# A change to a kernel

A Trainium2 kernel in Tile for eight cores. Each change is traced through the code before it is run; then its result is given, and at the end why.

## The inputs

From the reference program:

~~~python
D_MODEL = 1024
BATCH = 1
SEQ = 1024
DEPTH = 2
GRID_W = 64
CTX_LEN = 256
N_MIXERS = 2
MIXER_MLA = 0
MIXER_CONV = 1
N_A = (DEPTH + 1) // 2
N_B = DEPTH // 2
MLA_HEADS = 8
Q_LORA = 384
KV_LORA = 128
NOPE_DIM = 128
ROPE_DIM = 64
V_DIM = 128
QK_DIM = NOPE_DIM + ROPE_DIM
ROPE_THETA = 10000.0
Q_BLOCK = 128
CONV_WIDTH = 31
FFN_DIM = 2816
FFN_CONV_WIDTH = 3
EPS = 1e-6
kernel_name = "hybrid_mla_conformer_dit_block"
_drawn_inputs = setup_float32
def setup_float32(seed: int = 0) -> dict:
    key = jax.random.key(0)
    ks = iter(jax.random.split(key, 40))
    f32 = jnp.float32
    D = D_MODEL
    def nrm(shape, scale):
        return jax.random.normal(next(ks), shape, f32) * scale
    def gain(shape):
        return 1.0 + nrm(shape, 0.05)
    return {
        "x": nrm((BATCH, SEQ, D), 1.0),
        "c": nrm((BATCH, D), 1.0),
        "ctx": nrm((BATCH, CTX_LEN, D), 1.0),
        "c_ctx": nrm((D,), 1.0),
        "w_mod": nrm((DEPTH, D, 6 * D), 0.5 * D ** -0.5),
        "b_mod": nrm((DEPTH, 6 * D), 0.01),
        "g_pre_mix": gain((DEPTH, D)),
        "g_post_mix": gain((DEPTH, D)),
        "g_pre_ffn": gain((DEPTH, D)),
        "g_post_ffn": gain((DEPTH, D)),
        "mla_w_dqkv": nrm((N_A, D, Q_LORA + KV_LORA + ROPE_DIM), D ** -0.5),
        "mla_g_q": gain((N_A, Q_LORA)),
        "mla_w_uq": nrm((N_A, Q_LORA, MLA_HEADS * QK_DIM), Q_LORA ** -0.5),
        "mla_g_kv": gain((N_A, KV_LORA)),
        "mla_w_ukv": nrm((N_A, KV_LORA, MLA_HEADS * (NOPE_DIM + V_DIM)), KV_LORA ** -0.5),
        "mla_w_o": nrm((N_A, MLA_HEADS * V_DIM, D), (MLA_HEADS * V_DIM) ** -0.5),
        "cv_w_pw1": nrm((N_B, D, 2 * D), D ** -0.5),
        "cv_b_pw1": nrm((N_B, 2 * D), 0.01),
        "cv_w_dw": nrm((N_B, CONV_WIDTH, D), CONV_WIDTH ** -0.5),
        "cv_b_dw": nrm((N_B, D), 0.01),
        "cv_g_ln": gain((N_B, D)),
        "cv_b_ln": nrm((N_B, D), 0.01),
        "cv_w_pw2": nrm((N_B, D, D), D ** -0.5),
        "cv_b_pw2": nrm((N_B, D), 0.01),
        "ffn_w_up": nrm((DEPTH, D, 2 * FFN_DIM), D ** -0.5),
        "ffn_w_dw": nrm((DEPTH, FFN_CONV_WIDTH, 2 * FFN_DIM), FFN_CONV_WIDTH ** -0.5),
        "ffn_b_dw": nrm((DEPTH, 2 * FFN_DIM), 0.01),
        "ffn_w_down": nrm((DEPTH, FFN_DIM, D), FFN_DIM ** -0.5),
    }
def setup_float32(seed=0):
    import zlib
    import numpy as np
    out = dict(_drawn_inputs(seed))
    spreads = {}
    factors = {'g_pre_mix': 3.317,
     'g_post_mix': 2.821,
     'g_post_ffn': 2.79,
     'mla_g_q': 8.0,
     'mla_g_kv': 3.296,
     'cv_b_pw1': 30.586,
     'cv_b_dw': 22.934,
     'cv_g_ln': 3.549,
     'cv_b_ln': 38.613,
     'cv_b_pw2': 28.891,
     'ffn_b_dw': 8.0}
    for name, (base, spread) in spreads.items():
        noise = np.random.default_rng([zlib.crc32(name.encode()), seed]).standard_normal(out[name].shape)
        drawn = base * np.exp(spread * noise) if base else spread * noise
        out[name] = jnp.asarray(drawn.astype(out[name].dtype))
    for name, factor in factors.items():
        out[name] = (out[name] * factor).astype(out[name].dtype)
    return out
def setup_inputs():
    return {k: jnp.asarray(v).astype(jnp.bfloat16) for k, v in setup_float32(0).items()}
~~~

## The kernel

This version passes the check below. Parts that the changes do not touch are left out, as marked.

~~~python
import contextlib
import numpy as np
import concourse.bass as bass
import concourse.tile as tile
from concourse import mybir
from concourse.replica_groups import get_cc_xor_peer_info
F32 = mybir.dt.float32
BF = mybir.dt.bfloat16
AF = mybir.ActivationFunctionType
ALU = mybir.AluOpType
AX = mybir.AxisListType
GROUPS = [list(range(8))]
D = 1024
HALO = 2
W0 = 128 + 2 * HALO
CTXR = 32
XC = W0 + CTXR
QI = 8 * W0
NKEY = 1280
FF = 2816
FJ = 22
EPS = 1e-6
SM = float(1.0 / np.sqrt(192.0))
def input_shard_spec():
    return {"ctx": (None, ("core_a", "core_b", "hbm"), None)}
# ... lines 26 to 43 left out
def bc(ap, shape):
    return ap.to_broadcast(shape)
def kernel(tc, ins, outs):
    nc = tc.nc
    out = outs[0]
    act, vec, pool_e, pe, sp = nc.scalar, nc.vector, nc.gpsimd, nc.tensor, nc.sync
# ... lines 50 to 54 left out
    with es:
        es.enter_context(tc.manual_schedule())
        wst = es.enter_context(tc.tile_pool(name="wst", bufs=7, side="right"))
        cst = es.enter_context(tc.tile_pool(name="cst", bufs=1))
        trk = es.enter_context(tc.tile_pool(name="trk", bufs=1))
        tmp = es.enter_context(tc.tile_pool(name="tmp", bufs=3))
        es_att = contextlib.ExitStack()
        att = es_att.enter_context(tc.tile_pool(name="att", bufs=1, side="right"))
        atp = es.enter_context(tc.tile_pool(name="atp", bufs=1, reuse_waits="tile"))
        def ptile(tag="P"):
            return atp.tile([128, NKEY], BF, name=tag, tag=tag, bufs=4 if tag == "P" else 2)
        def pview(shape, tag="P"):
            n = int(np.prod(shape[1:]))
            names = "abcd"[:len(shape) - 1]
            pat = "p (%s) -> p %s" % (" ".join(names), " ".join(names))
            return ptile(tag)[:, 0:n].rearrange(pat, **dict(zip(names, shape[1:])))
        esq = contextlib.ExitStack()
        qsd = esq.enter_context(tc.tile_pool(name="qsd", bufs=1))
        pools = [wst]
        cnt = [0]
        NB = [7, 3]
        def wtile():
            n = cnt[0]
            cnt[0] += 1
            if len(pools) > 1 and n % 11 >= 7:
                return pools[1].tile([128, 4096], BF, name="w2", tag="w2")
            return wst.tile([128, 4096], BF, name="w", tag="w")
        x = ins["x"]
        LNE, SIL = "natural_log_exp_and_others", "silu_and_others"
        act.preload_act_table_set(LNE)
        identf = cst.tile([128, 128], F32, name="identf")
        ones_f = qsd.tile([128, 128], F32, name="ones_f")
        pool_e.memset(ones_f[:], 1.0)
        pool_e.affine_select(out=identf[:], in_=ones_f[:], pattern=[[1, 128]], compare_op=ALU.is_equal, fill=0.0, base=0, channel_multiplier=-1)
        cc = qsd.tile([16, 128], BF, name="cc")
        sp.dma_start(out=cc[0:8, :], in_=ins["c"].rearrange("o (j p) -> (o j) p", p=128))
        sp.dma_start(out=cc[8:16, :], in_=ins["c_ctx"].rearrange("(j p) -> j p", p=128))
        xo = qsd.tile([128, D], BF, name="xo")
        xh = qsd.tile([36, D], BF, name="xh")
# ... lines 94 to 99 left out
        v0 = qsd.tile([116, 128], BF, name="v0")
        pool_e.dma_start(out=v0[0:96, :], in_=ins["b_mod"].rearrange("l (j p) -> (l j) p", p=128))
# ... lines 102 to 105 left out
        tab = cst.tile([128, XC + 2], F32, name="tab")
        sp.dma_start(out=tab[:], in_=tab_d[bass.ds(pid_s, 1), :, :].rearrange("o p c -> (o p) c"))
        wdk = qsd.tile([128, 8, 192], BF, name="wdk")
        sp.dma_start(out=wdk[:], in_=ins["mla_w_dqkv"][0, :, 384:576].rearrange("(k p) n -> p k n", p=128))
        ident = cst.tile([128, 128], BF, name="ident")
        vec.tensor_copy(out=ident[:], in_=identf[:])
        ones = cst.tile([128, 128], BF, name="ones")
        vec.memset(ones[:], 1.0)
        epsb = cst.tile([128, 1], F32, name="epsb")
        vec.memset(epsb[:], EPS)
        seed = cst.tile([128, 2], BF, name="seed")
        for i, nb in enumerate((7, 1)):
            vec.tensor_copy(out=seed[:, i:i + 1], in_=ones[:, bass.ds((pid_v + nb) % 8, 1)])
        junk = cst.tile([128, 512], BF, name="junk")
        vec.memset(junk[:], 0.0)
        dupm = qsd.tile([128, 2, 64], BF, name="dupm")
        vec.tensor_tensor(out=dupm[:, 0, :], in0=ident[:, 0:64], in1=ident[:, 64:128], op=ALU.add)
        vec.tensor_copy(out=dupm[:, 1, :], in_=dupm[:, 0, :])
        def preload(name):
            act.preload_act_table_set(name)
        es_ps = contextlib.ExitStack()
        ps = es_ps.enter_context(tc.tile_pool(name="ps0", bufs=8, space=bass.MemoryType.PSUM))
        def mmt(shape, dt=F32, p=None):
            return (p or ps).tile(shape, dt, name="mm", tag="mm")
        def warm(n, p=None):
            w = mmt([128, 512], F32, p)
            for _ in range(n):
                pe.matmul(w[:], lhsT=ones[:], rhs=junk[:], start=True, stop=True)
        cps = mmt([128, 16], BF)
        pe.transpose(cps[:], cc[:], ident[0:16, 0:16])
        cth = qsd.tile([128, 16], F32, name="cth")
        act.activation(out=cth[:], in_=cps[:], func=AF.Exp, scale=-1.0)
        vec.tensor_scalar(out=cth[:], in0=cth[:], scalar1=1.0, scalar2=None, op0=ALU.add)
        vec.reciprocal(out=cth[:], in_=cth[:])
        c32 = qsd.tile([128, 16], F32, name="c32")
        vec.tensor_tensor(out=c32[:], in0=cth[:], in1=cps[:], op=ALU.mult)
        cT = att.tile([128, 8, 4], BF, name="cT")
        c32v = c32[:].rearrange("p (a k) -> p k a", a=2)
        vec.tensor_copy(out=cT[:, :, 0:2], in_=c32v)
        vec.tensor_tensor(out=cT[:, :, 2:4], in0=c32v, in1=cT[:, :, 0:2], op=ALU.subtract)
        xT = trk.tile([128, 8, XC], F32, name="xT")
        sqx = tmp.tile([128, 8, XC], BF, name="sqx", tag="sqy", bufs=1)
# ... lines 148 to 150 left out
        vec.tensor_copy(out=xT[:, :, 0:2], in_=p2[:, :, 0:2])
        vec.tensor_copy(out=xT[:, :, 130:XC], in_=p2[:, :, 2:36])
# ... lines 153 to 165 left out
        msA = qsd.tile([128, 2, 2], F32, name="msA")
        msA2 = qsd.tile([128, 2, 2], F32, name="msA2")
        vec.tensor_copy(out=msA2[:], in_=mps[:, :, 2:4])
        vec.tensor_tensor(out=msA[:], in0=mps[:, :, 0:2], in1=msA2[:], op=ALU.add)
        wdq = qsd.tile([128, 8, 384], BF, name="wdq")
        wukv = att.tile([128, 2048], BF, name="wukv")
        wuq = qsd.tile([128, 3, 1536], BF, name="wuq")
        mA = qsd.tile([128, 8, 4], F32, name="mA")
# ... lines 174 to 181 left out
        def rstd_from(ps_ap, n, wname, shape, dt=F32, bufs=4):
            r0 = tmp.tile(shape, F32, name=wname + "l", tag="rln", bufs=2)
            act.activation(out=r0[:], in_=ps_ap, func=AF.Ln, scale=1.0 / n, bias=epsb[:, 0:1])
            r = tmp.tile(shape, dt, name=wname, tag="rstd%s" % dt, bufs=bufs)
            act.activation(out=r[:], in_=r0[:], func=AF.Exp, scale=-0.5)
            return r
# ... lines 188 to 191 left out
        v0T = cst.tile([128, 116], F32, name="v0T")
        p = mmt([128, 116], BF)
        pe.transpose(p[:], v0[:], ident[0:116, 0:116])
        vec.tensor_copy(out=v0T[:], in_=p[:])
# ... lines 196 to 200 left out
        wkr = qsd.tile([128, 8, 128], BF, name="wkr")
        vec.tensor_copy(out=wkr[:, :, 0:64], in_=wdk[:, :, 128:192])
        for b, sb_ in [(0, 16), (16, 0), (32, 48), (48, 32)]:
            vec.tensor_copy(out=wkr[:, :, 64 + b:64 + b + 16], in_=wdk[:, :, 128 + sb_:128 + sb_ + 16])
        wqr = qsd.tile([128, 3, 8, 128], BF, name="wqr")
        wuq_h = wuq[:].rearrange("p k (h c) -> p k h c", h=8)
        mAc = cst.tile([128, 2, 16], F32, name="mAc")
# ... lines 208 to 210 left out
        def affine_A(g_ap, scale_ap, name):
            t = cst.tile([128, 8], F32, name=name)
            vec.scalar_tensor_tensor(out=t[:], in0=scale_ap, scalar=1.0, in1=g_ap, op0=ALU.add, op1=ALU.mult)
            return t
        A0 = affine_A(g_pre_mix(0), mAc[:, 0, 8:16], "A0")
        A0c = affine_A(g_pre_mix(0), mAc[:, 1, 8:16], "A0c")
        xn = tmp.tile([128, 8, XC], F32, name="xn", tag="sqy", bufs=1)
        h32 = trk.tile([128, 8, XC], F32, name="h32", tag="actT")
        hT = qsd.tile([128, 8, XC], BF, name="hT")
        hL = qsd.tile([128, 8, XC], BF, name="hL")
        cs = [128, 8, CTXR]
        vec.tensor_tensor(out=xn[:, :, W0:XC], in0=xT[:, :, W0:XC], in1=bc(rx[:, W0:XC].unsqueeze(1), cs), op=ALU.mult)
        pool_e.tensor_tensor(out=h32[:, :, W0:XC], in0=xn[:, :, W0:XC], in1=bc(A0c[:].unsqueeze(2), cs), op=ALU.mult)
        pool_e.tensor_tensor(out=h32[:, :, W0:XC], in0=h32[:, :, W0:XC], in1=bc(mAc[:, 1, 0:8].unsqueeze(2), cs), op=ALU.add)
        pool_e.tensor_copy(out=hT[:, :, W0:XC], in_=h32[:, :, W0:XC])
        pool_e.tensor_tensor(out=hL[:, :, W0:XC], in0=h32[:, :, W0:XC], in1=hT[:, :, W0:XC], op=ALU.subtract)
# ... lines 227 to 235 left out
        sx0 = trk.tile([128, XC], F32, name="sx0", tag="sx", bufs=2)
        vec.tensor_copy(out=sx0[:], in_=sps[:])
        KC = XC - HALO
# ... lines 239 to 247 left out
        sqk = tmp.tile([128, KC], BF, name="sqk", tag="sqk", bufs=1)
# ... lines 249 to 251 left out
        send = qsd.tile([128, 2, 160], BF, name="send")
        kr2 = tmp.tile([128, KC], BF, name="kr2", tag="kr2", bufs=1)
        vec.tensor_tensor(out=kr2[:], in0=krp[:], in1=tab[:, HALO:XC], op=ALU.mult)
# ... lines 255 to 257 left out
        vec.tensor_copy(out=send[:, 1, 0:128], in_=kd[:, 0:128])
        vec.tensor_copy(out=send[:, 1, 128:160], in_=kd[:, 130:162])
# ... lines 260 to 268 left out
        v1 = att.tile([96, 128], BF, name="v1")
# ... lines 270 to 274 left out
        v3 = att.tile([88, 4, 128], BF, name="v3")
        v4 = att.tile([128, 2, 128], BF, name="v4")
# ... lines 277 to 286 left out
        kv = att.tile([128, 2, 8, 160], BF, name="kv")
# ... lines 288 to 291 left out
        vec.tensor_copy(out=wqr[:, :, :, 0:64], in_=wuq_h[:, :, :, 128:192])
        for b, sb_ in [(0, 16), (16, 0), (32, 48), (48, 32)]:
            vec.tensor_copy(out=wqr[:, :, :, 64 + b:64 + b + 16], in_=wuq_h[:, :, :, 128 + sb_:128 + sb_ + 16])
        wukT = att.tile([128, 8, 128], BF, name="wukT")
        def wuk_transposes():
            for h4 in range(0, 8, 4):
                p = mmt([128, 4, 128], BF)
                for j in range(4):
                    h = h4 + j
                    pe.transpose(p[:, j, :], wukv[:, 256 * h:256 * h + 128], ident[:])
                act.activation(out=wukT[:, h4:h4 + 4, :], in_=p[:], func=AF.Copy)
        cqp = [mmt([128, W0]) for _ in range(3)]
        sqq = tmp.tile([128, 3, W0], BF, name="sqq", tag="sqq", bufs=1)
# ... lines 305 to 315 left out
        cqn = qsd.tile([128, 3, W0], BF, name="cqn")
        for m in range(3):
            vec.scalar_tensor_tensor(out=cqn[:, m, :], in0=cqp[m][:], scalar=gq[:, m:m + 1], in1=rq[:], op0=ALU.mult, op1=ALU.mult)
        qa = att.tile([128, QI], BF, name="qa")
        q2 = att.tile([128, QI], BF, name="q2")
        tabs = qsd.tile([128, W0], F32, name="tabs")
        vec.tensor_scalar(out=tabs[:], in0=tab[:, 0:W0], scalar1=SM, scalar2=None, op0=ALU.mult)
        def q_nope(h, pool=None):
            qp = mmt([128, W0], F32, pool)
            for k in range(3):
                pe.matmul(qp[:], lhsT=wuq[:, k, 192 * h:192 * h + 128], rhs=cqn[:, k, :], start=k == 0, stop=k == 2)
            qn = tmp.tile([128, W0], BF, name="qn", tag="qn")
            act.activation(out=qn[:], in_=qp[:], func=AF.Copy)
            ql = tmp.tile([128, W0], BF, name="ql", tag="ql")
            lo = lambda: vec.tensor_tensor(out=ql[:], in0=qp[:], in1=qn[:], op=ALU.subtract)
            if pool is None:
                lo()
                return h, qn, ql
            return (h, qn, ql), lo
        def q_rope(h, pool=None):
            rp = mmt([128, W0], F32, pool)
            for k in range(3):
                pe.matmul(rp[:], lhsT=wqr[:, k, h, :], rhs=cqn[:, k, :], start=k == 0, stop=k == 2)
            rot = lambda: vec.tensor_tensor(out=q2[:, W0 * h:W0 * (h + 1)], in0=rp[:], in1=tabs[:], op=ALU.mult)
            if pool is None:
                rot()
            return rot
        def q_absorb(h, hi, lo, pool=None):
            ap_ = mmt([128, W0], F32, pool)
            pe.matmul(ap_[:], lhsT=wukT[:, h, :], rhs=hi[:], start=True, stop=False)
            pe.matmul(ap_[:], lhsT=wukT[:, h, :], rhs=lo[:], start=False, stop=True)
            act.activation(out=qa[:, W0 * h:W0 * (h + 1)], in_=ap_[:], func=AF.Copy, scale=SM)
# ... lines 348 to 355 left out
        V = att.tile([128, 10, 128], BF, name="V")
        es_ps.close()
        def load_up(l, j2, wt=None):
            wt = wt or wtile()
            wv = wt[:].rearrange("p (k g n) -> p k g n", k=8, g=2)
            wu_d = ins["ffn_w_up"][l].rearrange("(k p) (g n) -> p k g n", p=128, g=2)
            for g in range(2):
                sp.dma_start(out=wv[:, :, g, :], in_=wu_d[:, :, g, 256 * j2:256 * (j2 + 1)])
            return wv
        es_ps = contextlib.ExitStack()
        psm = es_ps.enter_context(tc.tile_pool(name="psm", bufs=2, space=bass.MemoryType.PSUM, reuse_waits="tile"))
        es_sc = contextlib.ExitStack()
        psc = es_sc.enter_context(tc.tile_pool(name="psc", bufs=2, space=bass.MemoryType.PSUM, reuse_waits="tile"))
        oL = att.tile([128, QI], BF, name="oL")
        NT = (QI + 127) // 128
        def score_part(t, s, M, n0, n):
            pe.matmul(s[0:M, n0:n0 + n], lhsT=qa[:, 128 * t:128 * t + M], rhs=kvK[:, n0:n0 + n], start=True, stop=False)
            pe.matmul(s[0:M, n0:n0 + n], lhsT=q2[:, 128 * t:128 * t + M], rhs=kvR[:, n0:n0 + n], start=False, stop=True)
        def rowmax(s, M):
            nm = tmp.tile([128, 1], F32, name="nm", tag="nm")
            vec.tensor_reduce(out=nm[0:M, :], in_=s[0:M, 0:NKEY], axis=AX.X, op=ALU.max, negate=True)
            return nm
        def expo(s, M, nm):
            P = ptile()
            sm = tmp.tile([128, 1], F32, name="sm", tag="sm")
            act.activation(out=P[0:M, :], in_=s[0:M, 0:NKEY], func=AF.Exp, bias=nm[0:M, :], accum_out=sm[0:M, :])
            return P, M, sm
        def norm(P, M, sm):
            ri = tmp.tile([128, 1], F32, name="ri", tag="ri")
            vec.reciprocal(out=ri[0:M, :], in_=sm[0:M, :])
            vec.tensor_scalar(out=P[0:M, :], in0=P[0:M, :], scalar1=ri[0:M, :], scalar2=None, op0=ALU.mult)
        def pt_half(PT, P, M, half):
            p = mmt([128, 5, 128], BF, psm)
            t5 = 5 * half
            for j in range(5):
                pe.transpose(p[:, j, 0:M], P[0:M, 128 * (t5 + j):128 * (t5 + j + 1)], ident[0:M, 0:M])
            if half == 0:
                vec.tensor_copy(out=PT[:, t5:t5 + 5, 0:M], in_=p[:, :, 0:M])
            else:
                act.activation(out=PT[:, t5:t5 + 5, 0:M], in_=p[:, :, 0:M], func=AF.Copy)
        def pv2(t, PT, M):
            o = mmt([128, 128], F32, psm)
            for j in range(10):
                pe.matmul(o[:, 0:M], lhsT=V[:, j, :], rhs=PT[:, j, 0:M], start=j == 0, stop=j == 9)
            vec.tensor_copy(out=oL[:, 128 * t:128 * t + M], in_=o[:, 0:M])
        vT = cst.tile([128, 96], F32, name="vT")
        dwT = cst.tile([128, 4, 88], F32, name="dwT")
        cdT = cst.tile([128, 31 * 8], BF, name="cdT")
        mB = att.tile([128, 8, 10], F32, name="mB")
        msB = att.tile([128, 10], F32, name="msB")
# ... lines 406 to 419 left out
        def ex_V():
            for t5 in range(0, 10, 5):
                p = mmt([128, 5, 128], BF, psm)
                for j in range(5):
                    pe.transpose(p[:, j, :], kvK[:, 128 * (t5 + j):128 * (t5 + j + 1)], ident[:])
                if t5:
                    act.activation(out=V[:, t5:t5 + 5, :], in_=p[:], func=AF.Copy)
                else:
                    vec.tensor_copy(out=V[:, t5:t5 + 5, :], in_=p[:])
        def ex_v1():
            p = mmt([128, 96], BF, psm)
            pe.transpose(p[:], v1[:], ident[0:96, 0:96])
            act.activation(out=vT[:], in_=p[:], func=AF.Copy)
        def ex_v3():
            p = mmt([128, 4, 88], BF, psm)
            for i in range(4):
                pe.transpose(p[:, i, :], v3[:, i, :], ident[0:88, 0:88])
            act.activation(out=dwT[:], in_=p[:], func=AF.Copy)
        def ex_v4():
            p = mmt([128, 2, 128], BF, psm)
            pe.transpose(p[:, 0, :], v4[:, 0, :], ident[:])
            pe.transpose(p[:, 1, 0:120], v4[0:120, 1, :], ident[0:120, 0:120])
            act.activation(out=cdT[:, 0:128], in_=p[:, 0, :], func=AF.Copy)
            act.activation(out=cdT[:, 128:248], in_=p[:, 1, 0:120], func=AF.Copy)
# ... lines 444 to 447 left out
        b_dw = vT[:, 64:72]
# ... lines 449 to 453 left out
        oT = att.tile([128, 8, W0], BF, name="oT")
        def heads(hs, p):
            for n, h in enumerate(hs):
                pe.matmul(p[:, n, :], lhsT=wukv[:, 256 * h + 128:256 * h + 256], rhs=oL[:, W0 * h:W0 * (h + 1)], start=n == 0, stop=n == len(hs) - 1)
            dst = oT[:, hs[0]:hs[-1] + 1, :]
            if hs[0] == 0:
                vec.tensor_copy(out=dst, in_=p[:, 0:len(hs), :])
            else:
                act.activation(out=dst, in_=p[:, 0:len(hs), :], func=AF.Copy)
        def wo_part(k0, k1, ms):
            for k in range(k0, k1):
                for m in ms:
                    pe.matmul(yw[m // 3][:, m % 3, :], lhsT=wo[k // 4][:, (k % 4) * 1024 + 128 * m:(k % 4) * 1024 + 128 * (m + 1)], rhs=oT[:, k, :],
                              start=k == 0 and m % 3 == 0, stop=k == 7 and m in (2, 5, 7))
        ex_, pt_, qn_ = {}, {}, {}
        for i in range(NT + 4):
            M = min(128, QI - 128 * i)
            live, tr = i < NT, 0 <= i - 3 < NT
            s = psc.tile([128, 1536], F32, name="sc", tag="sc") if live else None
# ... lines 473 to 479 left out
            if tr:
                P, Mt, _ = ex_[i - 3]
                PT = pview([128, 10, 128], "PT")
# ... lines 483 to 500 left out
            if i == 4:
                esq.close()
                pools.append(es.enter_context(tc.tile_pool(name="wst2", bufs=4, reuse_waits="tile")))
# ... lines 504 to 507 left out
            if i == NT:
                es_sc.close()
                psw = es_ps.enter_context(tc.tile_pool(name="psw", bufs=6, space=bass.MemoryType.PSUM, reuse_waits="tile"))
# ... lines 511 to 520 left out
        late = es.enter_context(tc.tile_pool(name="late", bufs=1, reuse_waits="tile"))
        m0c = cst.tile([128, 32], F32, name="m0c")
        m1c = cst.tile([128, 48], F32, name="m1c")
        pool_e.tensor_tensor(out=m0c[:].rearrange("p (r j) -> p r j", r=8), in0=mB[:, :, 0:4], in1=bmT[:, 16:48].rearrange("p (r j) -> p r j", r=8), op=ALU.add)
        pool_e.tensor_tensor(out=m1c[:].rearrange("p (r j) -> p r j", r=8), in0=mB[:, :, 4:10], in1=bmT[:, 48:96].rearrange("p (r j) -> p r j", r=8), op=ALU.add)
        def mul8(a, b, name, n=8):
            t = cst.tile([128, n], F32, name=name)
            pool_e.tensor_tensor(out=t[:], in0=a, in1=b, op=ALU.mult)
            return t[:]
        def aff8(g_ap, scale_ap, name):
            t = cst.tile([128, 8], F32, name=name)
            pool_e.tensor_scalar(out=t[:], in0=scale_ap, scalar1=1.0, scalar2=None, op0=ALU.add)
            pool_e.tensor_tensor(out=t[:], in0=t[:], in1=g_ap, op=ALU.mult)
            return t[:]
        C0m = mul8(g_post_mix(0), m0c[:, 0:8], "C0m")
# ... lines 536 to 545 left out
        hb = cst.tile([128, 16], F32, name="hb")
        pool_e.tensor_scalar(out=hb[:], in0=b_pw1, scalar1=0.5, scalar2=None, op0=ALU.mult)
        deferred = []
        def run_deferred(n=1):
            for _ in range(n):
                if deferred:
                    deferred.pop(0)()
        xc = trk.tile([128, 2, 8, W0], BF, name="xc")
        GR = [(0, 3), (3, 6), (6, 8)]
        def chain(emit_y, groups, W, xin, sx, C, A, B, nxt=None, bias=None, edges=None, pool=None):
            st = mmt([128, 3, W], F32, pool or ps)
            sq = tmp.tile([128, 3, 8, W], BF, name="sqy", tag="sqy", bufs=1)
            xb, cy = xc[:, 0, :, 0:W], xc[:, 1, :, 0:W]
            def stats(*ms):
                for m in ms:
                    for i in range(3):
                        pe.matmul(st[:, i, :], lhsT=ones[:], rhs=sq[:, i, m, :], start=m == 0 and i == 0, stop=m == 7 and i == 2)
            def prods(m, n):
                vec.tensor_tensor(out=sq[:, 1:3, m:m + n, :], in0=bc(cy[:, m:m + n, :].unsqueeze(1), [128, 2, n, W]), in1=xc[:, :, m:m + n, 0:W], op=ALU.mult)
            for gi, ms in enumerate(groups):
                p = emit_y(ms)
                m0, n = ms[0], len(ms)
                def cys(on_act):
                    for m in ms:
                        if (m in (0, 3) if bias is None else m == 3) != on_act:
                            continue
                        pm, b = p[:, m - m0, :], bias and bias[1][:, m:m + 1]
                        if on_act:
                            act.activation(out=cy[:, m, :], in_=pm, func=AF.Identity if b else AF.Copy, scale=C[:, m:m + 1], **({"bias": b} if b else {}))
                        else:
                            vec.tensor_scalar(out=cy[:, m, :], in0=pm, scalar1=C[:, m:m + 1], scalar2=b, op0=ALU.mult, **({"op1": ALU.add} if b else {}))
                if bias is None:
                    act.activation(out=sq[:, 0, m0:m0 + n, :], in_=p, func=AF.Square)
                    cys(True)
                    cys(False)
                else:
                    cys(False)
                    cys(True)
                    for m in ms:
                        act.activation(out=sq[:, 0, m, :], in_=p[:, m - m0, :], func=AF.Square, bias=bias[0][:, m:m + 1])
                prods(m0, n)
                if gi >= 2:
                    stats(*groups[gi - 2])
            stats(*groups[-2])
            stats(*groups[-1])
            warm(13, pool or ps)
            lr = tmp.tile([128, W], F32, name="lr", tag="rln", bufs=2)
            act.activation(out=lr[:], in_=st[:, 0, :], func=AF.Ln, scale=1.0 / D, bias=epsb[:, 0:1])
            r = tmp.tile([128, W], F32, name="ry", tag="rstd%s" % F32, bufs=4)
            act.activation(out=r[:], in_=lr[:], func=AF.Exp, scale=-0.5)
            rb = tmp.tile([128, W], BF, name="rb", tag="rr", bufs=2)
            act.activation(out=rb[:], in_=lr[:], func=AF.Exp, scale=-0.5)
            sn = trk.tile([128, W], F32, name="sn", tag="sx", bufs=2)
            t1 = tmp.tile([128, 8, W], BF, name="ct1", tag="ct1", bufs=1)
            def scale_y(g):
                k0, k1 = GR[g]
                (pool_e if g == 2 else vec).tensor_tensor(out=t1[:, k0:k1, :], in0=cy[:, k0:k1, :], in1=bc(rb[:].unsqueeze(1), [128, k1 - k0, W]), op=ALU.mult)
            vec.tensor_tensor(out=sn[:], in0=st[:, 2, :], in1=r[:], op=ALU.mult)
            scale_y(0)
            vec.scalar_tensor_tensor(out=sn[:], in0=st[:, 1, :], scalar=2.0, in1=sn[:], op0=ALU.mult, op1=ALU.add)
            scale_y(1)
            vec.tensor_tensor(out=sn[:], in0=sn[:], in1=r[:], op=ALU.mult)
            scale_y(2)
            vec.tensor_tensor(out=sn[:], in0=sn[:], in1=sx, op=ALU.add)
            rxb = rstd_from(sn[:], D, "rxn", [128, W], BF, 2)
            for k0, k1 in GR:
                (pool_e if k0 == 6 else vec).tensor_tensor(out=t1[:, k0:k1, :], in0=t1[:, k0:k1, :], in1=xb[:, k0:k1, :], op=ALU.add)
            h = trk.tile([128, 8, W], BF, name="h", tag="h")
            masks = tab[:, XC:XC + 2]
            def scale_x(g):
                k0, k1 = GR[g]
                (pool_e if g == 2 else vec).tensor_tensor(out=t1[:, k0:k1, :], in0=t1[:, k0:k1, :], in1=bc(rxb[:].unsqueeze(1), [128, k1 - k0, W]), op=ALU.mult)
            def mask_h(g):
                if not edges:
                    return
                k0, k1 = GR[g]
                e0, e1 = edges
                hv = h[:, k0:k1, e0:e1 + 1:e1 - e0]
                vec.tensor_tensor(out=hv, in0=hv, in1=bc(masks.unsqueeze(1), [128, k1 - k0, 2]), op=ALU.mult)
            def add_b(k):
                if k in (1, 2, 5):
                    act.activation(out=h[:, k, :], in_=t1[:, k, :], func=AF.Identity, scale=A[:, k:k + 1], bias=B[:, k:k + 1])
                else:
                    (pool_e if k == 7 else vec).tensor_scalar(out=h[:, k, :], in0=t1[:, k, :], scalar1=A[:, k:k + 1], scalar2=B[:, k:k + 1], op0=ALU.mult, op1=ALU.add)
            scale_x(0)
            scale_x(1)
# ... lines 632 to 642 left out
            xo_ = trk.tile([128, 8, W], F32, name="xres", tag="xres", bufs=2)
            def f(k):
                tx = tmp.tile([128, 2, W], F32, name="tx", tag="tx", bufs=2)
                pool_e.tensor_tensor(out=tx[:], in0=cy[:, k:k + 2, :], in1=bc(r[:].unsqueeze(1), [128, 2, W]), op=ALU.mult)
                deferred.insert(0, lambda: pool_e.tensor_tensor(out=xo_[:, k:k + 2, :], in0=tx[:], in1=xin[:, k:k + 2, :], op=ALU.add))
# ... lines 648 to 653 left out
        def ffn_up(l, h, W, first, hooks={}):
            Wo = W - 2
            at = trk.tile([128, FJ, Wo], BF, name="actT", tag="actT")
            pend = None
            nxt2 = []
            def second():
                if nxt2:
                    t3, p, w2, t2, W_ = nxt2.pop(0)
                    vec.scalar_tensor_tensor(out=t3[:], in0=p[:, 2:W_], scalar=w2, in1=t2[:], op0=ALU.mult, op1=ALU.add)
            def finish(j, res):
                sg = tmp.tile([128, Wo], BF, name="sg", tag="sg", bufs=3)
                act.activation(out=sg[:], in_=res[0][:], func=AF.Silu)
                pool_e.tensor_tensor(out=at[:, j, :], in0=sg[:], in1=res[1][:], op=ALU.mult)
                run_deferred()
            for j2 in range(FJ // 2):
                wv = load_up(l, j2, first if j2 == 0 else None)
                for jj in range(2):
                    j = 2 * j2 + jj
                    res = []
                    for g in range(2):
# ... lines 674 to 681 left out
                        t = tmp.tile([128, Wo], F32, name="t0", tag="t0", bufs=3)
                        act.activation(out=t[:], in_=p[:, 1:W - 1], func=AF.Identity, scale=w1, bias=bb)
                        t2 = tmp.tile([128, Wo], F32, name="t1", tag="t1", bufs=3)
                        vec.scalar_tensor_tensor(out=t2[:], in0=p[:, 0:W - 2], scalar=w0, in1=t[:], op0=ALU.mult, op1=ALU.add)
                        second()
                        t3 = tmp.tile([128, Wo], F32 if g == 0 else BF, name="t2%d" % g, tag="t2%d" % g, bufs=3)
# ... lines 688 to 705 left out
            return at, wd
        def mm_wo(ms):
            wo_part(7 if ms[0] == 0 else 0, 8, ms)
            return yw[ms[0] // 3][:, 0:len(ms), :]
# ... lines 710 to 714 left out
        ps = es_ps.enter_context(tc.tile_pool(name="ps2", bufs=8, space=bass.MemoryType.PSUM, reuse_waits="tile"))
        es_att.close()
        dgp = es.enter_context(tc.tile_pool(name="dgp", bufs=4, side="right", reuse_waits="tile"))
        W2 = 130
        u = pview([128, 8, 160])
        us = [late.tile([128, 4, 2, 15], BF, name="us%d" % i) for i in range(2)]
        ug = [ptile("PT")[:, 0:960].rearrange("p (r a b c) -> p r a b c", r=8, a=4, b=2) for i in range(2)]
        cdv = cdT[:].rearrange("p (t j) -> p t j", j=8)
        TS = 17
        def build_diag(j):
            nt = TS if j == 1 else 31
            dg = dgp.tile([128, nt, 128], BF, name="dg%d" % nt, tag="dg%d" % nt, bufs=1 if j == 1 else 4)
            dgs[j] = dg
            return [(dg, j, t0, t1) for t0, t1 in ((0, 16), (16, nt))]
        def fill_diag(dg, j, t0, t1):
            pool_e.affine_select(out=dg[:, t0:t1, :], in_=bc(cdv[:, t0:t1, j].unsqueeze(2), [128, t1 - t0, 128]), pattern=[[0, t1 - t0], [1, 128]],
                                 compare_op=ALU.is_equal, fill=0.0, base=0, channel_multiplier=-1)
        cdf = late.tile([128, 31, 2], F32, name="cdf")
        pool_e.tensor_copy(out=cdf[:], in_=cdv[:, :, 0:2])
        dgs = {}
        PEJ = [2, 3, 4, 5, 1, 6, 7]
        todo = [part for j in PEJ[0:5] for part in build_diag(j)]
        def next_fill():
            fill_diag(*todo.pop(0))
# ... lines 739 to 741 left out
        GD = [(0, 1, 2), (3, 4, 5), (6,), (7,)]
        yt = [mmt([128, len(ms), W2], F32, ps) for ms in GD]
        JA = 6
        def down(gi, j0, j1):
            ms = GD[gi]
            for j in range(j0, j1):
                for m in ms:
                    pe.matmul(yt[gi][:, m - ms[0], :], lhsT=wd[j // 4][:, j % 4, 128 * m:128 * (m + 1)], rhs=at[:, j, :],
                              start=j == 0 and m == ms[0], stop=j == FJ - 1 and m == ms[-1])
        for j in range(JA):
            for gi in range(4):
                down(gi, j, j + 1)
        def mm_down(ms):
            gi = GD.index(ms)
            down(gi, JA, FJ)
            return yt[gi][:]
        crep = late.tile([128, 8, 128], F32, name="crep", tag="crep")
        pool_e.tensor_copy(out=crep[:], in_=bc(C1f.unsqueeze(2), [128, 8, 128]))
# ... lines 760 to 762 left out
        def halo_in(i):
            js = slice(4 * i, 4 * i + 4)
            for mask, nb, side, c0 in [(maskL, 7, 1, 0), (maskR, 1, 0, 145)]:
                g = ug[i][:, bass.ds((pid_v + nb) % 8, 1), :, side, :].rearrange("p o a c -> p (o a) c")
                vec.tensor_scalar(out=u[:, js, c0:c0 + 15], in0=g, scalar1=mask, scalar2=None, op0=ALU.mult)
        for j2 in range(4):
# ... lines 769 to 772 left out
            for jj in range(2):
# ... lines 774 to 780 left out
                th = tmp.tile([128, W2], F32, name="th", tag="t0", bufs=3)
                act.activation(out=th[:], in_=pg[:], func=AF.Tanh, scale=0.5, bias=hb[:, 8 + j:9 + j])
                a2 = tmp.tile([128, W2], F32, name="a2", tag="t1", bufs=3)
                vec.tensor_scalar(out=a2[:], in0=pa[:], scalar1=0.5, scalar2=hb[:, j:j + 1], op0=ALU.mult, op1=ALU.add)
                vec.scalar_tensor_tensor(out=u[:, j, 15:145], in0=th[:], scalar=1.0, in1=a2[:], op0=ALU.add, op1=ALU.mult)
                run_deferred(2)
                if j == 6:
                    halo_in(0)
            if j2 % 2:
                i = j2 // 2
                js = slice(4 * i, 4 * i + 4)
                vec.tensor_scalar(out=u[:, js, 15:16], in0=u[:, js, 15:16], scalar1=maskL, scalar2=None, op0=ALU.mult)
                vec.tensor_scalar(out=u[:, js, 144:145], in0=u[:, js, 144:145], scalar1=maskR, scalar2=None, op0=ALU.mult)
                vec.tensor_copy(out=us[i][:, :, 0, :], in_=u[:, js, 17:32])
                vec.tensor_copy(out=us[i][:, :, 1, :], in_=u[:, js, 128:143])
# ... lines 796 to 808 left out
        run_deferred(99)
        W3 = 130
        vv = pview([128, 8, W3])
        sqv = tmp.tile([128, 8, W3], BF, name="sqv", tag="sqy", bufs=1)
        st = mmt([128, 2, W3], F32, ps)
        acc = late.tile([128, 3, W3], F32, name="acc")
        streams = [[(0, t) for t in range(0, 16)], [(0, t) for t in range(16, 31)], [(1, t) for t in range(TS, 31)]]
        started = set()
        def dve_taps(n):
            for _ in range(n):
                i = max(range(3), key=lambda q: len(streams[q]))
                if not streams[i]:
                    return
                j, t = streams[i].pop(0)
                uu = u[:, j, t:t + W3]
                if i not in started:
                    started.add(i)
                    vec.tensor_scalar(out=acc[:, i, :], in0=uu, scalar1=cdf[:, t, j:j + 1], scalar2=b_dw[:, j:j + 1] if i != 1 else None, op0=ALU.mult, **({"op1": ALU.add} if i != 1 else {}))
                else:
                    vec.scalar_tensor_tensor(out=acc[:, i, :], in0=uu, scalar=cdf[:, t, j:j + 1], in1=acc[:, i, :], op0=ALU.mult, op1=ALU.add)
        order = []
        def conv_stats(j):
            first, last = not order, len(order) == 7
            order.append(j)
            pe.matmul(st[:, 0, :], lhsT=ones[:], rhs=vv[:, j, :], start=first, stop=False)
            pe.matmul(st[:, 1, :], lhsT=ones[:], rhs=sqv[:, j, :], start=False, stop=last)
        for i, j in enumerate(PEJ):
            if j not in dgs:
                for part in build_diag(j):
                    fill_diag(*part)
            dg = dgs[j]
            p = mmt([128, W3], F32, ps)
            nt = TS if j == 1 else 31
            for t in range(nt):
                pe.matmul(p[:], lhsT=dg[:, t, :], rhs=u[:, j, t:t + W3], start=t == 0, stop=t == nt - 1)
            dve_taps(8)
            if j == 1:
                p1 = p
            else:
                act.activation(out=vv[:, j, :], in_=p[:], func=AF.Identity, bias=b_dw[:, j:j + 1])
                act.activation(out=sqv[:, j, :], in_=p[:], func=AF.Square, bias=b_dw[:, j:j + 1])
            if i >= 2 and PEJ[i - 2] != 1:
                conv_stats(PEJ[i - 2])
        dve_taps(99)
        vec.tensor_tensor(out=vv[:, 0, :], in0=acc[:, 0, :], in1=acc[:, 1, :], op=ALU.add)
        vec.tensor_tensor(out=vv[:, 1, :], in0=p1[:], in1=acc[:, 2, :], op=ALU.add)
        act.activation(out=sqv[:, 0:2, :], in_=vv[:, 0:2, :], func=AF.Square)
        for j in (6, 7, 0, 1):
            conv_stats(j)
        warm(11, ps)
        mu = tmp.tile([128, W3], BF, name="mu", tag="mu", bufs=1)
        act.activation(out=mu[:], in_=st[:, 0, :], func=AF.Copy, scale=1.0 / D)
        var = tmp.tile([128, W3], F32, name="var", tag="rstd%s" % F32, bufs=4)
        act.activation(out=var[:], in_=st[:, 0, :], func=AF.Square, scale=1.0 / D)
        z = pview([128, 8, W3])
        tz = tmp.tile([128, 8, W3], BF, name="tz", tag="ct1", bufs=1)
        def center(g):
            k0, k1 = GR[g]
            vec.tensor_tensor(out=tz[:, k0:k1, :], in0=vv[:, k0:k1, :], in1=bc(mu[:].unsqueeze(1), [128, k1 - k0, W3]), op=ALU.subtract)
        vec.scalar_tensor_tensor(out=var[:], in0=st[:, 1, :], scalar=1.0 / D, in1=var[:], op0=ALU.mult, op1=ALU.subtract)
        center(0)
        vec.tensor_scalar(out=var[:], in0=var[:], scalar1=0.0, scalar2=None, op0=ALU.max)
        rl = rstd_from(var[:], 1, "rl", [128, W3], BF, 2)
        preload(SIL)
        center(1)
        center(2)
        for k0, k1 in GR[::-1]:
            vec.tensor_tensor(out=tz[:, k0:k1, :], in0=tz[:, k0:k1, :], in1=bc(rl[:].unsqueeze(1), [128, k1 - k0, W3]), op=ALU.mult)
        for k0, k1 in GR[::-1]:
            for q in range(k0, k1):
                if k0 == 6:
                    act.activation(out=z[:, q, :], in_=tz[:, q, :], func=AF.Silu, scale=g_ln[:, q:q + 1], bias=b_ln[:, q:q + 1])
                else:
                    vec.tensor_scalar(out=tz[:, q, :], in0=tz[:, q, :], scalar1=g_ln[:, q:q + 1], scalar2=b_ln[:, q:q + 1], op0=ALU.mult, op1=ALU.add)
            if k0 < 6:
                act.activation(out=z[:, k0:k1, :], in_=tz[:, k0:k1, :], func=AF.Silu)
        preload(LNE)
        yp = [mmt([128, len(ms), W3], F32, ps) for ms in GD]
        KO = [6, 7, 3, 4, 5, 0, 1, 2]
        def pw2_part(gi, k0, k1):
            ms = GD[gi]
            for n in range(k0, k1):
                k = KO[n]
                for m in ms:
                    pe.matmul(yp[gi][:, m - ms[0], :], lhsT=wp2[k // 4][:, (k % 4) * 1024 + 128 * m:(k % 4) * 1024 + 128 * (m + 1)], rhs=z[:, k, :],
                              start=n == 0 and m == ms[0], stop=n == 7 and m == ms[-1])
        for n in range(4):
            for gi in range(4):
                pw2_part(gi, n, n + 1)
        def mm_pw2(ms):
            gi = GD.index(ms)
            pw2_part(gi, 4, 8)
            return yp[gi][:]
        h3, x3, sx = chain(mm_pw2, GD, W3, x2[:, :, :], sx[:], C1m, A1f, B1f, (1, 129), (b_pw2, bc2), (0, 129))
        Crow = late.tile([128, 1024], F32, name="Crow")
        x3r = ptile()[:, 0:1024]
        def mk_crow():
            for q in range(2):
                p = mmt([128, 512], F32, ps)
                for k in range(4):
                    pe.matmul(p[:, 128 * k:128 * (k + 1)], lhsT=crep[:, 4 * q + k, :], rhs=identf[:], start=True, stop=True)
                act.activation(out=Crow[:, 512 * q:512 * (q + 1)], in_=p[:], func=AF.Copy)
        def mk_x3r():
            op = mmt([128, 1024], BF, ps)
            for k in range(8):
                pe.transpose(op[:, 128 * k:128 * (k + 1)], xc[:, 0, k, 0:128], ident[:])
            act.activation(out=x3r, in_=op[:], func=AF.Copy)
        at, wd = ffn_up(1, h3, W3, gate_t, {10: mk_crow, 20: mk_x3r})
        CH = [(0, 512), (512, 256), (768, 256)]
        yr = [mmt([128, n], F32, ps) for _, n in CH]
        SC = [(256 * i, 256) for i in range(4)]
# ... lines 920 to 923 left out
        JL = 6
        def down_row(q, j0, j1):
            c0, n = CH[q]
            for j in range(j0, j1):
                pe.matmul(yr[q][:], lhsT=at[:, j, :], rhs=wd[j // 4][:, j % 4, c0:c0 + n], start=j == 0, stop=j == FJ - 1)
# ... lines 929 to 931 left out
        ssq = tmp.tile([128, 3], F32, name="ssq", tag="ssq", bufs=1)
        yc = late.tile([128, 1024], F32, name="yc", tag="crep")
        bq = tmp.tile([128, 2], F32, name="bq", tag="bq", bufs=1)
        for q, (c0, n) in enumerate(CH):
            down_row(q, JL, FJ)
            act.activation(out=junk[:, 0:n], in_=yr[q][:], func=AF.Square, accum_out=ssq[:, q:q + 1])
            if q < 2:
                vec.scalar_tensor_tensor(out=bq[:, q:q + 1], in0=ssq[:, q:q + 1], scalar=1.0 / D, in1=bq[:, 0:1] if q else epsb[:, 0:1], op0=ALU.mult, op1=ALU.add)
            vec.tensor_tensor(out=yc[:, c0:c0 + n], in0=yr[q][:], in1=Crow[:, c0:c0 + n], op=ALU.mult)
        rfl = tmp.tile([128, 1], F32, name="rfl", tag="rfl", bufs=1)
        act.activation(out=rfl[:], in_=ssq[:, 2:3], func=AF.Ln, scale=1.0 / D, bias=bq[:, 1:2])
        rf = tmp.tile([128, 1], F32, name="rf", tag="rf", bufs=1)
        act.activation(out=rf[:], in_=rfl[:], func=AF.Exp, scale=-0.5)
        mine = ptile()[:, 0:1024]
        ov = out[0].rearrange("(r p) f -> p r f", p=128)
        def to_rank0(core, node):
            return get_cc_xor_peer_info(core, core % 8, node_id_4=node)
# ... lines 949 to 967 left out
~~~

## The check

Each version is built for the chip and then run in the instruction-level simulator with its race detector on. The run must end, and the outputs must be finite and agree with the reference within bounds. A version can fail by a data race, a semaphore race, a deadlock, NaN or inf, wrong values, a read of memory that it has not written, or a refusal by the build. The simulator fills memory that was never written with NaN and refuses most reads of bytes that still belong to an earlier tile. Tile gives a tile its slot at its first write; tiles of one tag take their slots in the order in which the code first writes them, while other ready work may be reordered; a deadlock over slots is found when the kernel is built.

## Change 1, to the kernel above

~~~diff
--- before.py
+++ after.py
@@ -556,38 +556,52 @@
             st = mmt([128, 3, W], F32, pool or ps)
             sq = tmp.tile([128, 3, 8, W], BF, name="sqy", tag="sqy", bufs=1)
             xb, cy = xc[:, 0, :, 0:W], xc[:, 1, :, 0:W]
+            seen = []
             def stats(*ms):
                 for m in ms:
+                    seen.append(m)
                     for i in range(3):
-                        pe.matmul(st[:, i, :], lhsT=ones[:], rhs=sq[:, i, m, :], start=m == 0 and i == 0, stop=m == 7 and i == 2)
+                        pe.matmul(st[:, i, :], lhsT=ones[:], rhs=sq[:, i, m, :], start=len(seen) == 1 and i == 0, stop=len(seen) == 8 and i == 2)
             def prods(m, n):
                 vec.tensor_tensor(out=sq[:, 1:3, m:m + n, :], in0=bc(cy[:, m:m + n, :].unsqueeze(1), [128, 2, n, W]), in1=xc[:, :, m:m + n, 0:W], op=ALU.mult)
-            for gi, ms in enumerate(groups):
-                p = emit_y(ms)
-                m0, n = ms[0], len(ms)
-                def cys(on_act):
+            def plain():
+                for gi, ms in enumerate(groups):
+                    p = emit_y(ms)
+                    m0, n = ms[0], len(ms)
+                    act.activation(out=sq[:, 0, m0:m0 + n, :], in_=p, func=AF.Square)
                     for m in ms:
-                        if (m in (0, 3) if bias is None else m == 3) != on_act:
-                            continue
-                        pm, b = p[:, m - m0, :], bias and bias[1][:, m:m + 1]
-                        if on_act:
-                            act.activation(out=cy[:, m, :], in_=pm, func=AF.Identity if b else AF.Copy, scale=C[:, m:m + 1], **({"bias": b} if b else {}))
-                        else:
-                            vec.tensor_scalar(out=cy[:, m, :], in0=pm, scalar1=C[:, m:m + 1], scalar2=b, op0=ALU.mult, **({"op1": ALU.add} if b else {}))
-                if bias is None:
-                    act.activation(out=sq[:, 0, m0:m0 + n, :], in_=p, func=AF.Square)
-                    cys(True)
-                    cys(False)
-                else:
-                    cys(False)
-                    cys(True)
+                        if m in (0, 3):
+                            act.activation(out=cy[:, m, :], in_=p[:, m - m0, :], func=AF.Copy, scale=C[:, m:m + 1])
                     for m in ms:
-                        act.activation(out=sq[:, 0, m, :], in_=p[:, m - m0, :], func=AF.Square, bias=bias[0][:, m:m + 1])
-                prods(m0, n)
-                if gi >= 2:
-                    stats(*groups[gi - 2])
-            stats(*groups[-2])
-            stats(*groups[-1])
+                        if m not in (0, 3):
+                            vec.tensor_scalar(out=cy[:, m, :], in0=p[:, m - m0, :], scalar1=C[:, m:m + 1], scalar2=None, op0=ALU.mult)
+                    prods(m0, n)
+                    if gi >= 2:
+                        stats(*groups[gi - 2])
+                stats(*groups[-2])
+                stats(*groups[-1])
+            def biased():
+                by, bcy = bias
+                py = {}
+                for ms in groups:
+                    p = emit_y(ms)
+                    for m in ms:
+                        py[m] = p[:, m - ms[0], :]
+                def sqs(ms):
+                    for m in ms:
+                        act.activation(out=sq[:, 0, m, :], in_=py[m], func=AF.Square, bias=by[:, m:m + 1])
+                for ms in groups[0:2]:
+                    for m in ms:
+                        vec.tensor_scalar(out=cy[:, m, :], in0=py[m], scalar1=C[:, m:m + 1], scalar2=bcy[:, m:m + 1], op0=ALU.mult, op1=ALU.add)
+                    prods(ms[0], 3)
+                sqs(groups[0])
+                for m in (6, 7):
+                    act.activation(out=cy[:, m, :], in_=py[m], func=AF.Identity, scale=C[:, m:m + 1], bias=bcy[:, m:m + 1])
+                    sqs((m,))
+                prods(6, 2)
+                sqs(groups[1])
+                stats(0, 1, 2, 6, 7, 3, 4, 5)
+            (biased if bias else plain)()
             warm(13, pool or ps)
             lr = tmp.tile([128, W], F32, name="lr", tag="rln", bufs=2)
             act.activation(out=lr[:], in_=st[:, 0, :], func=AF.Ln, scale=1.0 / D, bias=epsb[:, 0:1])
@@ -811,8 +825,14 @@
         vv = pview([128, 8, W3])
         sqv = tmp.tile([128, 8, W3], BF, name="sqv", tag="sqy", bufs=1)
         st = mmt([128, 2, W3], F32, ps)
-        acc = late.tile([128, 3, W3], F32, name="acc")
-        streams = [[(0, t) for t in range(0, 16)], [(0, t) for t in range(16, 31)], [(1, t) for t in range(TS, 31)]]
+        acc = late.tile([128, 4, W3], F32, name="acc")
+        TP = 26
+        streams = [[(0, t) for t in range(0, 13)], [(0, t) for t in range(13, TP)], [(1, t) for t in range(TS, 31)]]
+        for t in range(TP, 31):
+            if t == TP:
+                pool_e.tensor_scalar(out=acc[:, 3, :], in0=u[:, 0, t:t + W3], scalar1=cdf[:, t, 0:1], scalar2=None, op0=ALU.mult)
+            else:
+                pool_e.scalar_tensor_tensor(out=acc[:, 3, :], in0=u[:, 0, t:t + W3], scalar=cdf[:, t, 0:1], in1=acc[:, 3, :], op0=ALU.mult, op1=ALU.add)
         started = set()
         def dve_taps(n):
             for _ in range(n):
@@ -821,9 +841,14 @@
                     return
                 j, t = streams[i].pop(0)
                 uu = u[:, j, t:t + W3]
-                if i not in started:
+                if i not in started and i != 1:
                     started.add(i)
-                    vec.tensor_scalar(out=acc[:, i, :], in0=uu, scalar1=cdf[:, t, j:j + 1], scalar2=b_dw[:, j:j + 1] if i != 1 else None, op0=ALU.mult, **({"op1": ALU.add} if i != 1 else {}))
+                    vec.tensor_scalar(out=acc[:, i, :], in0=uu, scalar1=cdf[:, t, j:j + 1], scalar2=b_dw[:, j:j + 1], op0=ALU.mult, op1=ALU.add)
+                elif i == 1 and len(streams[1]) == 0:
+                    vec.scalar_tensor_tensor(out=acc[:, 3, :], in0=uu, scalar=cdf[:, t, j:j + 1], in1=acc[:, 3, :], op0=ALU.mult, op1=ALU.add)
+                elif i not in started:
+                    started.add(i)
+                    vec.tensor_scalar(out=acc[:, i, :], in0=uu, scalar1=cdf[:, t, j:j + 1], scalar2=None, op0=ALU.mult)
                 else:
                     vec.scalar_tensor_tensor(out=acc[:, i, :], in0=uu, scalar=cdf[:, t, j:j + 1], in1=acc[:, i, :], op0=ALU.mult, op1=ALU.add)
         order = []
@@ -850,6 +875,7 @@
             if i >= 2 and PEJ[i - 2] != 1:
                 conv_stats(PEJ[i - 2])
         dve_taps(99)
+        vec.tensor_tensor(out=acc[:, 0, :], in0=acc[:, 0, :], in1=acc[:, 3, :], op=ALU.add)
         vec.tensor_tensor(out=vv[:, 0, :], in0=acc[:, 0, :], in1=acc[:, 1, :], op=ALU.add)
         vec.tensor_tensor(out=vv[:, 1, :], in0=p1[:], in1=acc[:, 2, :], op=ALU.add)
         act.activation(out=sqv[:, 0:2, :], in_=vv[:, 0:2, :], func=AF.Square)
@@ -892,12 +918,12 @@
                 for m in ms:
                     pe.matmul(yp[gi][:, m - ms[0], :], lhsT=wp2[k // 4][:, (k % 4) * 1024 + 128 * m:(k % 4) * 1024 + 128 * (m + 1)], rhs=z[:, k, :],
                               start=n == 0 and m == ms[0], stop=n == 7 and m == ms[-1])
-        for n in range(4):
+        for n in range(2):
             for gi in range(4):
                 pw2_part(gi, n, n + 1)
         def mm_pw2(ms):
             gi = GD.index(ms)
-            pw2_part(gi, 4, 8)
+            pw2_part(gi, 2, 8)
             return yp[gi][:]
         h3, x3, sx = chain(mm_pw2, GD, W3, x2[:, :, :], sx[:], C1m, A1f, B1f, (1, 129), (b_pw2, bc2), (0, 129))
         Crow = late.tile([128, 1024], F32, name="Crow")
~~~

### Trace

1. Hunks in order.
   - (a) `chain`: `seen` now drives the start/stop flags of `st`. The group loop splits into `plain()` and `biased()`, touching `sq` (tag `sqy`), `cy` = `xc[:, 1]`, the group PSUM tiles and the `st` bank.
   - (b) Conv: `acc` grows from [128, 3, 130] to [128, 4, 130] F32. `TP = 26`, `streams` is recut, and five taps move to `pool_e`.
   - (c) `dve_taps`: new branches for stream 1.
   - (d) One added `vec.tensor_tensor`, folding `acc[:, 3]` into `acc[:, 0]`.
   - (e) pw2 prefix `range(4)` becomes `range(2)`, and `pw2_part(gi, 4, 8)` becomes `(gi, 2, 8)`.

2. `plain()`. Does it repeat the old unbiased path? The old order was Square of the group, then `cys(True)` for m in (0, 3) on act, then `cys(False)` on vec, `prods`, and `stats` two groups back. The new order is the same with the same operands. For groups in ascending order, `len(seen) == 1 and i == 0` is m = 0 and `len(seen) == 8 and i == 2` is m = 7, so the flags match. For GD the stats are (0,1,2) at gi=2, (3,4,5) at gi=3, then (6,) and (7,). The calls with `bias` None are partly left out, but GR and GD both ascend.

3. `biased()`, by hand with GD and `(b_pw2, bc2)`.
   - `emit_y` runs for all four groups, and `py` gets keys 0 to 7: `py[4]` = `p[:, 1, :]` of `yp[1]`, `py[6]` and `py[7]` at index 0 of their own tiles.
   - Vec writes `cy` 0,1,2, then `prods(0, 3)`; then `cy` 3,4,5 and `prods(3, 3)`.
   - Act writes `sq[:, 0]` for 0,1,2, then `cy[6]`, `sq[:, 0, 6]`, `cy[7]`, `sq[:, 0, 7]`. Vec does `prods(6, 2)`, and act squares 3,4,5.
   - Every m has one `cy`, one Square and one product pair. `stats(0, 1, 2, 6, 7, 3, 4, 5)` reads only afterwards, so no slice of `sq` is read unwritten.

4. `st` flags in that order. Three column ranges share one bank: 3 × 130 × 4 = 1560 B of 2048. The Trainium skill's page "PSUM — Partial Sum Buffer" says a start clears the written-bits of the whole bank, and later matmuls overwrite where a bit is clear. Start falls on m = 0, i = 0 only. The first matmuls at i = 1 and i = 2 find clear bits and overwrite; the rest add. Stop falls on m = 5, i = 2, the last matmul. With the old constant, `m == 7` would have been fifth; `seen` handles that.

5. Could vec and act meet in one `yp` bank? Vec reads `yp[0]` for `cy` and act reads it for the squares. These are accesses to one tile, and Tile serializes a same-bank pair on different engines. All pw2 matmuls are issued before either reader. Banks 6 and 7 have act alone. No unordered pair is visible.

6. Slots. The first write of `sq` moves from act's cy/Square sequence to `prods` on vec, and needs `sqv` released by `conv_stats`. Those matmuls precede pw2 on PE and wait for nothing in chain. In tag `mm` the order of first writes stays `yp` × 4, `st`, `w`, because nothing else allocates between. That is six of eight bufs, with the conv `st` read earlier by `mu` and `var`. No cycle forms.

7. pw2 split. The prefix n = 0, 1 uses KO 6 and 7; the remainder n = 2..7 uses 3, 4, 5, 0, 1, 2. Start at n == 0 occurs once per tile and stop at n == 7 once. Each product is issued exactly once.

8. Tap coverage. The lengths are 13, 13, 14.
   - First trip: the longest is i = 2, so tap (1, 17) initializes `acc[:, 2]` with bias. Next i = 0, tap 0, initializes `acc[:, 0]` with bias.
   - Then i = 2 again leads only after 0 and 1 shrink: lengths are 12, 13, 13, so i = 1 follows. Tap 13 pops to 12 left, misses the empty test, and initializes `acc[:, 1]` without bias.
   - Middle trips take the `else`. The last stream-1 trip pops tap 25 with length 0 and adds into `acc[:, 3]`.
   - The total is 0..12, 13..24, 25, and 26..30 on Pool: 31 taps of channel block 0. Bias enters once. Block 1 keeps taps 17..30.
   - 40 vec taps fit in 7 × 8 calls.

9. Bounds and ordering of the Pool taps. `u[:, 0, 30:160]` ends exactly at 160. Columns 15..144 of block 0 come from the pw1 loop and both edges from `halo_in(0)` at j == 6, earlier in code. `cdf` was written by the earlier `pool_e.tensor_copy`. `acc[:, 3]` is initialized at t = 26 before any read. Vec's tap 25 and the fold depend on Pool through tile tracking. Pool's later `fill_diag` for 6 and 7 sits behind the taps; the taps wait on `u` and on earlier Pool work, so there is no loop. Each Q7 core rereads just its own 16 partitions.

10. Space: `acc` grows by 520 B per partition. The total cannot be formed from the printed lines.

11. Operand and engine legality. The new initial `pool_e.tensor_scalar` with a [128, 1] scalar has a printed twin in `add_b` for k == 7. But is `pool_e.scalar_tensor_tensor(out=acc[:, 3, :], ..., in1=acc[:, 3, :])` a Pool instruction at all? All operands are SBUF, so PSUM is no obstacle, and accumulation is F32. The Trainium skill's page "GPSIMD Engine Reference" names `tensor_tensor`, `tensor_copy`, `memset` and `iota`; it does not say whether this fused form is accepted there.

12. The printed code on that point: every existing `scalar_tensor_tensor` is on `vec`. `affine_A` forms (scale + 1) · g in one such vec instruction, while `aff8`, the same arithmetic on Pool, spends `pool_e.tensor_scalar` and then `pool_e.tensor_tensor`. `f(k)` also splits multiply and add on Pool. That pattern suggests, without proving, that the fused form is unavailable on Pool. The four taps t = 27..30 would then be refused before any run.

13. Weighing. The arithmetic, flags, slots, bounds and ordering of all hunks close. The riskiest new access is the Pool accumulate into `acc[:, 3, :]`: its data order closes through the initialization at `t == TP` and tile tracking, but its engine does not close from any line, and `aff8` points against it. A build refusal would be met first, ahead of any simulated fault. The forecast leans to a refusal by the build, with a pass a close second.

Verdict before the run: the build refuses it (chance of passing: 42 in 100).

### Result

The version was refused by the build.

~~~text
ValueError: I-2684: Engine Pool is invalid for TensorScalarPtr instruction. Must be DVE. A scalar_tensor_tensor runs only on the Vector engine (DVE), and the compiler refuses the program. Use nc.vector.scalar_tensor_tensor
~~~

## Trying a fix

Step 11 found it: the TensorScalarPtr refused on Engine Pool is the `pool_e.scalar_tensor_tensor` issued for t = 27 to 30. No other printed line puts it on Pool. The multiply and add need two Pool instructions and a product tile; tag `tx` supplies its slots.

~~~diff
--- before.py
+++ after.py
@@ -833,5 +833,7 @@
                 pool_e.tensor_scalar(out=acc[:, 3, :], in0=u[:, 0, t:t + W3], scalar1=cdf[:, t, 0:1], scalar2=None, op0=ALU.mult)
             else:
-                pool_e.scalar_tensor_tensor(out=acc[:, 3, :], in0=u[:, 0, t:t + W3], scalar=cdf[:, t, 0:1], in1=acc[:, 3, :], op0=ALU.mult, op1=ALU.add)
+                tq = tmp.tile([128, W3], F32, name="tq", tag="tx", bufs=2)
+                pool_e.tensor_scalar(out=tq[:], in0=u[:, 0, t:t + W3], scalar1=cdf[:, t, 0:1], scalar2=None, op0=ALU.mult)
+                pool_e.tensor_tensor(out=acc[:, 3, :], in0=acc[:, 3, :], in1=tq[:], op=ALU.add)
         started = set()
         def dve_taps(n):
~~~

Both replacement forms have printed Pool twins, in `add_b` and `affine_A`'s counterpart `aff8`. The [128, 130] F32 product fits a `tx` slot, whose earlier users the `run_deferred` calls have already issued, so no space is added and two slots rotate over four taps on one engine. What remains is a fault that the refusal hid: the 520 B growth of `acc`, or an order in left-out lines. A pass is likely. Chance of passing: 83 in 100.

The patched version passed the check.

The patched version passed, in a run and not on a chip, so the refusal is gone and no hidden fault showed. The patch cures the fault: four fused calls become eight Pool instructions, and the five taps stay on Pool. That earlier users of `tx` were all issued rests partly on left-out lines, where `f(k)` is called. The hunks in `chain` and pw2 were not tested alone.

## Why change 1 failed

The deciding rule comes from the message: a `scalar_tensor_tensor`, the fused form used here, runs only on the Vector engine. That Pool takes its two halves as separate instructions is shown by the patched version, which the build accepted. Before the change the lines were safe because every tap of `acc` ran on `vec`. The first fused call, at t = 27, is enough for the refusal; the call at t = 26 is a plain `tensor_scalar`.

On a chip. The build refuses this version, so no program exists and nothing reaches a chip.

The trace in hindsight. Step 12 decided it, by setting the fused Pool call against `affine_A` and `aff8`. Its other example, `f(k)`, is no evidence: it multiplies by `r`, a [128, W] tensor and not a per-partition scalar, so one `scalar_tensor_tensor` could not express that multiply and add on any engine.

Step 11 left open whether Pool takes the fused form, and the message settles it. Step 2 takes `GR` for a list of groups. It holds range bounds, which `scale_y` unpacks as `k0, k1`, and `chain` would loop over a pair such as (0, 3) as m = 0 and m = 3 alone. Its order therefore says nothing of the groups in the left-out calls.

The closed doubts on `biased()`, the stop flag and the pw2 split were not run in the refused version. The patched version keeps those hunks unchanged, so its pass supports them in the simulator. It also keeps `acc` at four rows, so the 520 B per partition that step 10 could not total do fit.

To carry over. When elementwise work moves from the Vector engine to Pool, check each instruction form against what Pool accepts: a `scalar_tensor_tensor` has to be split there, here into a `tensor_scalar` and a `tensor_tensor` with a tile between them.
